# A change to a kernel

A Trainium2 kernel in Tile. Each change is traced through the code before it is run; then its result is given, and at the end why.

## The inputs

From the reference program:

~~~python
D_MODEL = 2048
BATCH = 1
SEQ = 256
DEPTH = 1
HEAD_DIM = 64
N_Q_HEADS = 16
N_KV_HEADS = 2
GQA_GROUP = N_Q_HEADS // N_KV_HEADS
ATTN_WIDTH = N_Q_HEADS * HEAD_DIM
KV_WIDTH = N_KV_HEADS * HEAD_DIM
WINDOW = 128
BLOCK = 128
MIX_WIDTH = D_MODEL
CONV_WIDTH = MIX_WIDTH - ATTN_WIDTH
CONV_GROUP_SIZE = 64
N_CONV_GROUPS = CONV_WIDTH // CONV_GROUP_SIZE
CONV_KERNEL = 31
IN_WIDTH = ATTN_WIDTH + 2 * KV_WIDTH + 2 * CONV_WIDTH
D_FF = 5632
LN_EPS = 1e-5
DEEPNORM_ALPHA = (2.0 * DEPTH) ** 0.25
DEEPNORM_BETA = (8.0 * DEPTH) ** -0.25
ATTN_SCALE = 1.0 / math.sqrt(HEAD_DIM)
kernel_name = "hymba_swa_sink_conformer_conv_macaron_deepnorm"
_drawn_inputs = setup_inputs
def setup_inputs(seed: int = 0) -> dict:
    key = jax.random.key(seed)
    ks = jax.random.split(key, 24)
    L = DEPTH
    nrm = lambda k, shape, s: jax.random.normal(k, shape, jnp.float32) * s
    gain = lambda k, n: 1.0 + nrm(k, (L, n), 0.02)
    return {
        "x": nrm(ks[0], (BATCH, SEQ, D_MODEL), 1.0),
        "ffn1_w_gate": nrm(ks[1], (L, D_MODEL, D_FF), D_MODEL ** -0.5),
        "ffn1_w_up": nrm(ks[2], (L, D_MODEL, D_FF), D_MODEL ** -0.5),
        "ffn1_w_down": nrm(ks[3], (L, D_FF, D_MODEL), D_FF ** -0.5 * DEEPNORM_BETA),
        "ln1_g": gain(ks[4], D_MODEL),
        "ln1_b": nrm(ks[5], (L, D_MODEL), 0.02),
        "w_in": nrm(ks[6], (L, D_MODEL, IN_WIDTH), D_MODEL ** -0.5),
        "b_in": nrm(ks[7], (L, IN_WIDTH), 0.02),
        "attn_sinks": nrm(ks[8], (L, N_Q_HEADS), 0.5),
        "conv_dw_w": nrm(ks[9], (L, CONV_KERNEL, CONV_WIDTH), CONV_KERNEL ** -0.5),
        "conv_dw_b": nrm(ks[10], (L, CONV_WIDTH), 0.02),
        "conv_ln_g": gain(ks[11], CONV_WIDTH),
        "conv_ln_b": nrm(ks[12], (L, CONV_WIDTH), 0.02),
        "w_out": nrm(ks[13], (L, MIX_WIDTH, D_MODEL), MIX_WIDTH ** -0.5 * DEEPNORM_BETA),
        "b_out": nrm(ks[14], (L, D_MODEL), 0.02),
        "ln2_g": gain(ks[15], D_MODEL),
        "ln2_b": nrm(ks[16], (L, D_MODEL), 0.02),
        "ffn2_w_gate": nrm(ks[17], (L, D_MODEL, D_FF), D_MODEL ** -0.5),
        "ffn2_w_up": nrm(ks[18], (L, D_MODEL, D_FF), D_MODEL ** -0.5),
        "ffn2_w_down": nrm(ks[19], (L, D_FF, D_MODEL), D_FF ** -0.5 * DEEPNORM_BETA),
        "ln3_g": gain(ks[20], D_MODEL),
        "ln3_b": nrm(ks[21], (L, D_MODEL), 0.02),
    }
def setup_inputs(seed=0):
    import zlib
    import numpy as np
    out = dict(_drawn_inputs(seed))
    spreads = {}
    factors = {'ln1_g': 2.81,
     'b_in': 6.866,
     'attn_sinks': 48.72,
     'conv_dw_b': 6.252,
     'conv_ln_g': 102.507,
     'conv_ln_b': 102.192,
     'b_out': 29.601,
     'ln2_g': 2.712,
     'ln2_b': 2.874,
     'ln3_g': 23.669,
     'ln3_b': 22.844,
     'ln1_b': 5.714}
    for name, (base, spread) in spreads.items():
        noise = np.random.default_rng([zlib.crc32(name.encode()), seed]).standard_normal(out[name].shape)
        drawn = base * np.exp(spread * noise) if base else spread * noise
        out[name] = __import__('jax').numpy.asarray(drawn.astype(out[name].dtype))
    for name, factor in factors.items():
        out[name] = (out[name] * factor).astype(out[name].dtype)
    return out
~~~

## The kernel

This version passes the check below.

~~~python
import math
from contextlib import ExitStack
import concourse.bass as bass
import concourse.tile as tile
from concourse import mybir
from concourse._compat import with_exitstack
from concourse.masks import make_identity
F32 = mybir.dt.float32
F32R = mybir.dt.float32r
BF16 = mybir.dt.bfloat16
I32 = mybir.dt.int32
AF = mybir.ActivationFunctionType
ALU = mybir.AluOpType
AX = mybir.AxisListType
PSUM = bass.MemoryType.PSUM
P = 128
D = 2048
S = 256
DFF = 5632
KT = D // P
JT = DFF // P
JA = 24
JT0 = 2
NC_ = D // 512
HD = 64
NT = 8
CK = 31
ALPHA = 2.0 ** 0.25
SCALE = 1.0 / math.sqrt(HD)
EPS = 1e-5
NEG = -1e30
RSQRT_SEED = float(0x5F3759DF)
RAW_BUFS = 4
RING = 8
LEAD = 7
SKEW = 6
BC = 6
ORDER = "ccqqccqqccqqcc"
CAP = 4.0
CONV_AT = (1, 3, 1)
HB = 5
FINE = 2
POOL_FIRST = (0, 1, 2, 4)
POOL_SPAN = (20, 84)
POOL_SHARE = (4, 7)
ZB = 5
LN_AT = ((5, 0, 0), (5, 0, 1), (6, 1, 0), (6, 2, 0), (6, 1, 1), (6, 3, 0), (6, 0, 2), (6, 2, 1), (7, 3, 1), (7, 0, 2), (7, 0, 2), (8, 0, 2))
ATT = (1, 1, 2, 2, 4, 6, 7)
ENGINES = {getattr(mybir.EngineType, e) for e in ("PE", "DVE", "Activation", "Pool", "SP")}
class Steps:
    def __init__(self, nc, pool, sources, pooled, xT, x_raw, xcat):
        self.nc, self.pool, self.sources, self.pooled = nc, pool, sources, pooled
        self.xT, self.x_raw, self.xcat = xT, x_raw, xcat
        self.loaded = self.open = self.whole = self.done = self.used = self.now = 0
        self.jobs, self.ready = [], {}
        self.later, self.background, self.backlog = [], None, 0.0
    def get_x(self, k0, nk):
        k = slice(k0, k0 + nk)
        self.nc.sync.dma_start(self.x_raw[:, k], self.xT[:, k, :])
        self.jobs.append((None, self.x_raw[:, k], self.xcat[:, k]))
    def get(self, raw, n, at, width):
        src = self.sources[n // 2][:, (n % 2) * 1024 + at : (n % 2) * 1024 + at + width]
        self.nc.sync.dma_start(raw[:, at : at + width], src)
        self.jobs.append((n, raw[:, at : at + width], at))
    def load(self):
        while self.open < RAW_BUFS and self.loaded < 2 * len(self.sources):
            n = self.loaded
            self.loaded += 1
            self.open += 1
            raw = self.pool.tile([P, 1024], F32, tag="raw", name=f"raw{n}", bufs=RAW_BUFS)
            pieces = 2 if n < FINE else 1
            for q in range(pieces):
                if n < KT // 2:
                    self.get_x(2 * n + q, 2 // pieces)
                self.get(raw, n, q * 512, 1024 // pieces)
            self.jobs.append(("free", None, None))
    def split(self):
        nc = self.nc
        n, raw, at = self.jobs.pop(0)
        if n is None:
            nc.scalar.copy(at[:, :, 0, :], raw)
            nc.vector.tensor_tensor(out=at[:, :, 1, :], in0=raw, in1=at[:, :, 0, :].bitcast(F32), op=ALU.subtract)
        else:
            if n not in self.ready:
                self.ready[n] = [
                    self.pool.tile([P, 1024], F32R, tag=t, name=f"{t}{n}", bufs=RING) for t in ("hi", "lo")
                ]
            cols = slice(at, at + raw.shape[1])
            hi, lo = (t[:, cols] for t in self.ready[n])
            nc.scalar.copy(hi, raw)
            eng = nc.gpsimd if n in self.pooled else nc.vector
            eng.tensor_tensor(out=lo, in0=raw, in1=hi.bitcast(F32), op=ALU.subtract)
            if eng is nc.vector:
                self.vector(1.14)
            if cols.stop == 1024:
                self.whole = n + 1
        while self.jobs and self.jobs[0][0] == "free":
            self.jobs.pop(0)
            self.open -= 1
            self.load()
    def ahead(self, most):
        while most > 0 and self.jobs:
            n = self.jobs[0][0]
            if n is not None and n >= min(self.used + LEAD, self.done + RING):
                break
            self.split()
            most -= 1
    def take(self):
        n = self.used
        self.used += 1
        while n >= self.whole:
            self.split()
        return self.ready.pop(n)
    def release(self):
        self.done += 1
    def at(self, delay, work, after=False):
        self.later.append((self.now + delay, after, work))
    def vector(self, us):
        self.backlog += us
    def tensor(self, us):
        self.backlog = max(0.0, self.backlog - us)
    def step(self, us=2.6):
        self.now += 1
        self.tensor(us)
        for after in (False, True):
            due = [x for x in self.later if x[0] <= self.now and x[1] == after]
            self.later = [x for x in self.later if not (x[0] <= self.now and x[1] == after)]
            for x in due:
                x[2]()
            if not after:
                self.ahead(2)
        if self.background is not None:
            self.background()
@with_exitstack
def hybrid_layer(
    ctx: ExitStack, tc: tile.TileContext, xT, x, wt1, wu1, wd1, win, wout, wt2, wu2, wd2,
    rows, ln_cols, b_in, b_tok, sinks, cw, cpar, out,
):
    nc = tc.nc
    const = ctx.enter_context(tc.tile_pool(name="const", bufs=1))
    small = ctx.enter_context(tc.tile_pool(name="small", bufs=4))
    wpool = ctx.enter_context(tc.tile_pool(name="wpool", bufs=1))
    act = ctx.enter_context(tc.tile_pool(name="act", bufs=1))
    psA = ctx.enter_context(tc.tile_pool(name="psA", bufs=2, space=PSUM))
    psB = ctx.enter_context(tc.tile_pool(name="psB", bufs=3, space=PSUM))
    psC = ctx.enter_context(tc.tile_pool(name="psC", bufs=1, space=PSUM))
    xcat = act.tile([P, KT, 2, S], F32R, tag="xcat", name="xcat0")
    sources = []
    def add_ffn(wt, wu, wd):
        sources.extend(wt[q] for q in range(4))
        for j0, j1 in ((0, JA), (JA, JT)):
            for j in range(max(j0, JT0), j1):
                sources.extend((wu[j, 0], wu[j, 1]))
            for c in range(NC_):
                sources.extend(wd[c, g] for g in range(j0 // 4, j1 // 4))
    add_ffn(wt1, wu1, wd1)
    first = 2 * len(sources)
    sources.extend(win[i] for i in range(26))
    for half in (0, 1):
        for c in range(NC_):
            sources.extend(wout[c, 2 * half + g] for g in range(2))
    second = 2 * len(sources)
    add_ffn(wt2, wu2, wd2)
    pooled = {first + i for i in range(*POOL_SPAN) if i * POOL_SHARE[0] % POOL_SHARE[1] < POOL_SHARE[0]}
    for n in (first, second):
        pooled |= {n + i for i in POOL_FIRST}
    xt = act.tile([P, 2, D], F32, tag="xt", name="xt")
    st = Steps(nc, wpool, sources, pooled, xT, xt.rearrange("p b (k n) -> p (b k) n", n=S), xcat)
    st.load()
    ident = const.tile([P, P], F32, name="ident")
    make_identity(nc, ident)
    ident_b = const.tile([P, P], BF16, name="ident_b")
    nc.gpsimd.tensor_copy(ident_b, ident)
    mask = const.tile([P, 3 * P], BF16, name="mask")
    nc.gpsimd.memset(mask, 0.0)
    for lo_, base, mult, step in ((0, 0, 1, -1), (P, -1, -1, 1), (2 * P, 0, 1, -1)):
        nc.gpsimd.affine_select(
            out=mask[:, lo_ : lo_ + P], in_=mask[:, lo_ : lo_ + P], compare_op=ALU.is_ge,
            fill=NEG, base=base, pattern=[[step, P]], channel_multiplier=mult,
        )
    bias = const.tile([P, 26], F32, name="bias")
    cw_sb = const.tile([P, NT, CK], F32, name="cw_sb")
    cp_sb = const.tile([P, 3, NT], F32, name="cp_sb")
    psink = const.tile([P, NT, 2, 2], F32, name="psink")
    nsink = const.tile([P, NT, 2, 2], F32, name="nsink")
    def load_constants():
        nc.sync.dma_start(bias, b_in)
        nc.sync.dma_start(cw_sb, cw)
        nc.sync.dma_start(cp_sb, cpar)
        nc.sync.dma_start(
            psink, sinks.rearrange("t b h -> (t b h)").partition_broadcast(P).rearrange("p (t b h) -> p t b h", t=NT, b=2)
        )
        nc.gpsimd.tensor_scalar(out=nsink, in0=psink, scalar1=-1.0, scalar2=None, op0=ALU.mult)
    def load_tokens(b):
        nc.sync.dma_start(xt[:, b], x[b * P : (b + 1) * P, :])
        st.at(4, lambda: nc.scalar.mul(xt[:, b], xt[:, b], ALPHA))
    def row_chunk(r, c, name):
        t = act.tile([P, 512], F32, tag="bc", name=name, bufs=BC)
        nc.sync.dma_start(t, rows[r, c * 512 : (c + 1) * 512].partition_broadcast(P))
        return t
    def evacuate(ps, b, c, factor, stats):
        y = xt[:, b, c * 512 : (c + 1) * 512]
        nc.vector.scalar_tensor_tensor(out=y, in0=ps, scalar=factor, in1=y, op0=ALU.mult, op1=ALU.add)
        st.vector(0.6)
        if stats is not None:
            nc.vector.bn_stats(out=stats[b][:, c, :], in_=y)
    def new_stats(name):
        return [small.tile([P, NC_, 6], F32, tag=f"st{b}", name=f"{name}{b}", bufs=1) for b in range(2)]
    def rsqrt(var, y, between=()):
        v = small.tile([P, 1], F32, tag="rs_v", name="rs_v")
        w = small.tile([P, 1], F32, tag="rs_w", name="rs_w")
        t = small.tile([P, 1], F32, tag="rs_t", name="rs_t")
        nc.vector.tensor_scalar(out=v, in0=var, scalar1=EPS, scalar2=None, op0=ALU.add)
        nc.vector.tensor_scalar(
            out=y.bitcast(I32), in0=v.bitcast(I32), scalar1=-0.5, scalar2=RSQRT_SEED,
            op0=ALU.mult, op1=ALU.add,
        )
        nc.vector.tensor_scalar(out=w, in0=v, scalar1=-0.5, scalar2=None, op0=ALU.mult)
        for _ in range(3):
            if between:
                between.pop(0)()
            nc.vector.tensor_scalar(out=t, in0=y, scalar1=y, scalar2=w, op0=ALU.mult, op1=ALU.mult)
            nc.vector.tensor_scalar(out=y, in0=t, scalar1=1.5, scalar2=y, op0=ALU.add, op1=ALU.mult)
    waiting = []
    def norm_to_features(b, stats, par, gcol, xc):
        mv, r = par[:, b, 0:2], par[:, b, 2:3]
        zs, tps = [], []
        def turn(c):
            if c % 2 == 0:
                tps.append(psA.tile([P, 2, 4, P], F32, tag="gu", name=f"tp{b}_{c}"))
            tp = tps[c // 2][:, c % 2]
            for k in range(4):
                nc.tensor.transpose(tp[:, k], zs[c][:, k * P : (k + 1) * P], ident)
        def scale(c):
            tp = tps[c // 2][:, c % 2]
            k4, cols = slice(4 * c, 4 * c + 4), slice(b * P, (b + 1) * P)
            full = zs[c].rearrange("p (k n) -> p k n", k=4)
            for k in range(4):
                g, be = (lnp[:, gcol + n, 4 * c + k : 4 * c + k + 1] for n in range(2))
                nc.scalar.activation(full[:, k], tp[:, k], AF.Identity, scale=g, bias=be)
            nc.scalar.copy(xc[:, k4, 0, cols], full)
            waiting.append(lambda: nc.vector.tensor_tensor(
                out=xc[:, k4, 1, cols], in0=full, in1=xc[:, k4, 0, cols].bitcast(F32), op=ALU.subtract
            ))
        def settle(most=9):
            for _ in range(min(most, len(waiting))):
                waiting.pop(0)()
        nc.vector.bn_aggr(out=mv, in_=stats[b].rearrange("p c s -> p (c s)"))
        rsqrt(mv[:, 1:2], r, waiting)
        settle()
        for c in range(NC_):
            z = act.tile([P, 512], F32, tag="z", name=f"z{b}_{c}", bufs=ZB)
            nc.vector.tensor_scalar(
                out=z, in0=xt[:, b, c * 512 : (c + 1) * 512], scalar1=mv[:, 0:1], scalar2=r,
                op0=ALU.subtract, op1=ALU.mult,
            )
            zs.append(z)
        for n, c, what in LN_AT:
            st.at(n, lambda c=c, what=what: (turn(c) if what == 0 else scale(c) if what == 1 else settle(1)))
    def residuals(par, row, more, eng, start, every):
        def scale():
            for b in range(2):
                nc.vector.tensor_scalar(
                    out=par[:, b, 3:4], in0=par[:, b, 2:3], scalar1=ALPHA, scalar2=None, op0=ALU.mult
                )
        st.at(start, scale)
        for c in range(NC_):
            at = start + 1 + c * every
            def get(c=c, at=at):
                g, be = row_chunk(row, c, f"rg{row}_{c}"), row_chunk(row + 1, c, f"rb{row}_{c}")
                bo = row_chunk(more, c, f"ro{row}_{c}") if more is not None else None
                ys = [xt[:, b, c * 512 : (c + 1) * 512] for b in range(2)]
                work = [lambda: nc.scalar.mul(be, be, ALPHA)]
                if more is not None:
                    work.append(lambda: eng.tensor_tensor(out=be, in0=be, in1=bo, op=ALU.add))
                for b in range(2):
                    work.append(lambda b=b: nc.vector.tensor_scalar(
                        out=ys[b], in0=ys[b], scalar1=par[:, b, 0:1], scalar2=par[:, b, 3:4],
                        op0=ALU.subtract, op1=ALU.mult,
                    ))
                    work.append(lambda b=b: eng.tensor_tensor(out=ys[b], in0=ys[b], in1=g, op=ALU.mult))
                    work.append(lambda b=b: eng.tensor_tensor(out=ys[b], in0=ys[b], in1=be, op=ALU.add))
                for n, x_ in enumerate(work):
                    st.at(2 + n, x_, True)
            st.at(at, get, True)
    def norm_to_rows(b, stats, par, gb, store):
        mv, r = par[:, b, 0:2], par[:, b, 2:3]
        nc.vector.bn_aggr(out=mv, in_=stats[b].rearrange("p c s -> p (c s)"))
        def scaled(c):
            y = xt[:, b, c * 512 : (c + 1) * 512]
            nc.vector.scalar_tensor_tensor(
                out=y, in0=y, scalar=mv[:, 0:1], in1=gb[c][0], op0=ALU.subtract, op1=ALU.mult
            )
        scaled(0)
        rsqrt(mv[:, 1:2], r, [lambda c=c: scaled(c) for c in range(1, NC_)])
        for c in range(NC_):
            y = xt[:, b, c * 512 : (c + 1) * 512]
            nc.vector.scalar_tensor_tensor(out=y, in0=y, scalar=r, in1=gb[c][1], op0=ALU.mult, op1=ALU.add)
            store(b, c, y)
    def mm3(ps, s_hi, s_lo, m_hi, m_lo, start, stop):
        nc.tensor.matmul(ps, s_hi, m_hi, start=start, stop=False)
        nc.tensor.matmul(ps, s_hi, m_lo, start=False, stop=False)
        nc.tensor.matmul(ps, s_lo, m_hi, start=False, stop=stop)
    def token_mm(ps, lhs, k0, t, nk, b, w):
        for q in range(2):
            k = 2 * t + q
            at = (slice(None), k0 + k, slice(b * P, (b + 1) * P))
            n = slice(q * 512, (q + 1) * 512)
            mm3(ps, lhs[0][at], lhs[1][at], w[0][:, n], w[1][:, n], k == 0, k == nk - 1)
    def token_group(xc, skew):
        lhs = (xc[:, :, 0, :], xc[:, :, 1, :])
        ps = [psB.tile([P, 512], F32, tag="acc", name=f"grp{b}") for b in range(2)]
        held = []
        for t in range(skew):
            held.append(st.take())
            token_mm(ps[0], lhs, 0, t, KT, 0, held[t])
            st.step()
        for t in range(skew):
            token_mm(ps[1], lhs, 0, t, KT, 1, held[t])
            st.release()
            st.step()
        for t in range(skew, KT // 2):
            w = st.take()
            for b in range(2):
                token_mm(ps[b], lhs, 0, t, KT, b, w)
            st.release()
            st.step()
        return ps
    def tokens_by(lhs, k0, nk, factor, stats, finish):
        half = nk // 2
        order = [(c, t) for c in range(NC_) for t in range(half)]
        skew = SKEW if finish is not None else 0
        held, sums = [], {}
        for n, (c, t) in enumerate(order):
            if t == 0:
                sums[c] = [psB.tile([P, 512], F32, tag="acc", name=f"acc{b}") for b in range(2)]
            w = st.take()
            token_mm(sums[c][0], lhs, k0, t, nk, 0, w)
            if t == half - 1:
                evacuate(sums[c][0], 0, c, factor, stats)
            if n >= len(order) - skew:
                held.append((c, t, w))
            else:
                token_mm(sums[c][1], lhs, k0, t, nk, 1, w)
                st.release()
            if t == half - 1 and not held:
                evacuate(sums[c][1], 1, c, factor, stats)
            if n == len(order) - 1 and skew:
                finish(0)
            st.step()
        for n, (c, t, w) in enumerate(held):
            token_mm(sums[c][1], lhs, k0, t, nk, 1, w)
            st.release()
            if t == half - 1:
                evacuate(sums[c][1], 1, c, factor, stats)
            if n == skew - 1:
                finish(1)
            st.step()
    def ffn(xc, tag, skew, begun, prepare, finish):
        with tc.tile_pool(name=f"ffn{tag}", bufs=2) as pool:
            for part, (j0, j1) in enumerate(((0, JA), (JA, JT))):
                n = j1 - j0
                hh = pool.tile([P, JA, S], F32R, tag="hh", name=f"hh{part}", bufs=1)
                hl = pool.tile([P, JA, S], F32R, tag="hl", name=f"hl{part}", bufs=1)
                if part == 0:
                    ps = token_group(xc, skew)
                    tp = psA.tile([P, 2, 512], F32, tag="gu", name="tph")
                    hts = []
                    def swiglu(ps=ps, hts=hts, pool=pool):
                        for b in range(2):
                            sl = pool.tile([P, S], F32, tag="sl", name="slt")
                            nc.scalar.activation(sl, ps[b][:, :S], AF.Silu)
                            ht = pool.tile([P, S], F32, tag="hf", name="ht")
                            nc.vector.tensor_tensor(out=ht, in0=sl, in1=ps[b][:, S:], op=ALU.mult)
                            hts.append(ht)
                    def turn(tp=tp, hts=hts, hh=hh, hl=hl):
                        for b in range(2):
                            for i in range(JT0):
                                nc.tensor.transpose(
                                    tp[:, i, b * P : (b + 1) * P], hts[b][:, i * P : (i + 1) * P], ident
                                )
                        nc.scalar.copy(hh[:, :JT0], tp[:, :, :S])
                        nc.vector.tensor_tensor(
                            out=hl[:, :JT0], in0=tp[:, :, :S], in1=hh[:, :JT0].bitcast(F32), op=ALU.subtract
                        )
                    swiglu()
                    st.at(2, turn)
                    begun()
                for j in range(JT0 if part == 0 else 0, n):
                    gu = psA.tile([P, 2, 512], F32, tag="gu", name="gu")
                    parts = []
                    for n4 in range(4):
                        m, h = divmod(n4, 2)
                        parts.append(st.take())
                        for q in range(8):
                            k = 8 * h + q
                            nc.tensor.matmul(
                                gu[:, m, :], parts[n4][0][:, q * P : (q + 1) * P],
                                xc[:, k].rearrange("p a n -> p (a n)"), start=k == 0, stop=False,
                            )
                        st.step(1.8)
                    for n4 in range(4):
                        m, h = divmod(n4, 2)
                        for q in range(8):
                            k = 8 * h + q
                            nc.tensor.matmul(
                                gu[:, m, S:], parts[n4][1][:, q * P : (q + 1) * P], xc[:, k, 0, :],
                                start=False, stop=k == KT - 1,
                            )
                        st.release()
                        if n4 == 1:
                            st.step(1.9)
                    corr = pool.tile([P, 2, S], F32, tag="corr", name="corr")
                    both = pool.tile([P, 2, S], F32, tag="both", name="both")
                    sl = pool.tile([P, S], F32, tag="sl", name="sl")
                    hf = pool.tile([P, S], F32, tag="hf", name="hf")
                    def gate(gu=gu, corr=corr, both=both, sl=sl):
                        nc.scalar.copy(corr, gu[:, :, S:])
                        nc.vector.tensor_tensor(out=both, in0=gu[:, :, :S], in1=corr, op=ALU.add)
                    def swish(both=both, sl=sl, hf=hf):
                        nc.scalar.activation(sl, both[:, 0], AF.Silu)
                        nc.vector.tensor_tensor(out=hf, in0=sl, in1=both[:, 1], op=ALU.mult)
                    def split(j=j, hf=hf, hh=hh, hl=hl):
                        nc.scalar.copy(hh[:, j], hf)
                        nc.vector.tensor_tensor(
                            out=hl[:, j], in0=hf, in1=hh[:, j].bitcast(F32), op=ALU.subtract
                        )
                    gate()
                    st.at(1, swish, True)
                    st.at(2, split, True)
                    st.step(1.9)
                if part == 1:
                    prepare(pool)
                stats = new_stats(f"st{tag}") if part == 1 else None
                tokens_by((hh, hl), 0, n, 0.5, stats, (lambda b: finish(b, stats)) if part == 1 else None)
    def params(name):
        return small.tile([P, 2, 4], F32, tag=name, name=name, bufs=1)
    lnp = const.tile([P, 4, KT], F32, name="lnp")
    const.tile([P, 8], F32, name="fill")
    def begun1():
        load_constants()
        nc.sync.dma_start(lnp, ln_cols)
        for b in range(2):
            st.at(8 + 4 * b, lambda b=b: load_tokens(b))
    x1 = act.tile([P, KT, 2, S], F32R, tag="xcat", name="xcat1")
    par1, par2, par3 = params("par1"), params("par2"), params("par3")
    ffn(xcat, "1", 0, begun1, lambda pool: None, lambda b, s: norm_to_features(b, s, par1, 0, x1))
    x2 = mixer(tc, nc, locals())
    rows3 = []
    def prepare3(pool):
        for c in range(NC_):
            g = pool.tile([P, 512], F32, tag=("corr", "both")[c % 2], name=f"g3{c}")
            nc.sync.dma_start(g, rows[5, c * 512 : (c + 1) * 512].partition_broadcast(P))
            rows3.append((g, row_chunk(6, c, f"b3{c}")))
    def store(b, c, y):
        nc.sync.dma_start(out[b * P : (b + 1) * P, c * 512 : (c + 1) * 512], y)
    ffn(
        x2, "2", SKEW, lambda: residuals(par2, 3, None, nc.vector, 4, 6), prepare3,
        lambda b, s: norm_to_rows(b, s, par3, rows3, store),
    )
def mixer(tc, nc, env):
    act, small, psA, psB, st = env["act"], env["small"], env["psA"], env["psB"], env["st"]
    xt, x1, mm3, tokens_by = env["xt"], env["x1"], env["mm3"], env["tokens_by"]
    bias, cw_sb, cp_sb, nsink, psink = (env[k] for k in ("bias", "cw_sb", "cp_sb", "nsink", "psink"))
    ident, ident_b, mask = env["ident"], env["ident_b"], env["mask"]
    blk = [slice(b * P, (b + 1) * P) for b in range(2)]
    with tc.tile_pool(name="mix", bufs=1) as pool:
        mh = pool.tile([P, 2 * NT, S], F32R, name="mh")
        ml = pool.tile([P, 2 * NT, S], F32R, name="ml")
        cv = pool.tile([P, NT, S], F32, name="cv")
        bk = act.tile([P, 512], F32, tag="bc", name="bk", bufs=BC)
        nc.sync.dma_start(bk, env["b_tok"].partition_broadcast(P))
        grp = env["token_group"](x1, SKEW)
        kvq = pool.tile([P, 2, 512], F32, name="kvq")
        kT = pool.tile([P, S], F32, name="kT")
        qTs = {t: pool.tile([P, S], F32, tag="qT", name="qT", bufs=3) for t in range(2)}
        v = [kvq[:, b, P : 2 * P] for b in range(2)]
        for b in range(2):
            nc.vector.tensor_tensor(out=kvq[:, b], in0=grp[b], in1=bk, op=ALU.add)
        def turn_first():
            tq = psA.tile([P, 2, 512], F32, tag="gu", name="tq")
            for b in range(2):
                for n, col in enumerate((0, 2, 3)):
                    nc.tensor.transpose(
                        tq[:, n // 2, (n % 2) * S + b * P : (n % 2) * S + (b + 1) * P],
                        kvq[:, b, col * P : (col + 1) * P], ident,
                    )
            nc.scalar.copy(kT, tq[:, 0, :S])
            nc.scalar.copy(qTs[0], tq[:, 0, S:])
            nc.scalar.copy(qTs[1], tq[:, 1, :S])
            attend(0)
            st.at(3, lambda: attend(1))
        st.at(1, turn_first)
        env["residuals"](env["par1"], 0, 2, nc.gpsimd, 3, 8)
        def features(ps):
            for half in range(2):
                w = st.take()
                for q in range(8):
                    k = 8 * half + q
                    n = slice(q * P, (q + 1) * P)
                    mm3(ps, w[0][:, n], w[1][:, n], x1[:, k, 0, :], x1[:, k, 1, :], k == 0, k == KT - 1)
                st.release()
                if half == 0:
                    st.step()
        hcs = [pool.tile([P, CK - 1 + S], F32, name=f"hc{i}") for i in range(HB)]
        for hc in hcs:
            nc.gpsimd.memset(hc[:, : CK - 1], 0.0)
        chains, todo = [], []
        def taps():
            while st.backlog < CAP:
                if not chains:
                    if len(todo) < 2:
                        return
                    for u in range(2):
                        i, hc = todo.pop(0)
                        acc = (psB.tile([P, 512], F32, tag="acc", name="conv") if u else env["psC"].tile([P, 512], F32, tag="conv", name="conv"))[:, :S]
                        chains.append([lambda k=k, i=i, hc=hc, acc=acc: tap(k, i, hc, acc) for k in range(CK)])
                for chain in chains[:]:
                    chain.pop(0)()
                    st.vector(0.4)
                    if not chain:
                        chains.remove(chain)
        def tap(k, i, hc, acc):
            if k == 0:
                nc.scalar.activation(
                    acc, hc[:, :S], AF.Identity, scale=cw_sb[:, i, 0:1], bias=cp_sb[:, 0, i : i + 1]
                )
            else:
                nc.vector.scalar_tensor_tensor(
                    out=acc if k < CK - 1 else cv[:, i], in0=hc[:, k : k + S], scalar=cw_sb[:, i, k : k + 1],
                    in1=acc, op0=ALU.mult, op1=ALU.add,
                )
        def glu(i, ps):
            hc = hcs[i % HB]
            sg = pool.tile([P, S], F32, tag="sg", name="sg", bufs=2)
            nc.scalar.activation(sg, ps[:, S:], AF.Sigmoid, bias=bias[:, 18 + i : 19 + i])
            nc.vector.scalar_tensor_tensor(
                out=hc[:, CK - 1 :], in0=ps[:, :S], scalar=bias[:, 10 + i : 11 + i], in1=sg,
                op0=ALU.add, op1=ALU.mult,
            )
            st.vector(0.4)
            todo.append((i, hc))
        spans = [slice(0, P), slice(P, 3 * P)]
        def attend(i):
            qT = qTs.pop(i)
            sc = psA.tile([P, 2, 512], F32, tag="gu", name="sc")
            rows = [slice(h * HD, (h + 1) * HD) for h in range(2)]
            for h in range(2):
                nc.tensor.matmul(sc[:, h, : 3 * P], ident_b, mask, start=True, stop=False)
            for h, r in enumerate(rows):
                nc.tensor.matmul(sc[:, h, :P], qT[r, :P], kT[r, :P], start=False, stop=False)
            for h, r in enumerate(rows):
                nc.tensor.matmul(sc[:, h, P : 3 * P], qT[r, P:], kT[r, :], start=False, stop=True)
            mx = small.tile([P, 2, 2], F32, tag="mx", name="mx")
            nm = small.tile([P, 2, 2], F32, tag="nm", name="nm")
            se = small.tile([P, 2, 2], F32, tag="se", name="se")
            sm = small.tile([P, 2, 2], F32, tag="sm", name="sm")
            pr = pool.tile([P, 2, 3 * P], F32, tag="pr", name="pr", bufs=2)
            pT = pool.tile([P, 2, 3 * P], F32, tag="pT", name="pT", bufs=2)
            tps = []
            st.tensor(1.6)
            def most():
                for b in range(2):
                    nc.vector.tensor_reduce(out=mx[:, b], in_=sc[:, :, spans[b]], axis=AX.X, op=ALU.max)
                nc.vector.scalar_tensor_tensor(
                    out=nm, in0=mx, scalar=-SCALE, in1=nsink[:, i], op0=ALU.mult, op1=ALU.min
                )
                nc.vector.tensor_tensor(out=se, in0=psink[:, i], in1=nm, op=ALU.add)
                st.vector(1.5)
            def exps():
                for h in range(2):
                    for b in range(2):
                        nc.scalar.activation(
                            pr[:, h, spans[b]], sc[:, h, spans[b]], AF.Exp, bias=nm[:, b, h : h + 1], scale=SCALE,
                            accum_out=sm[:, b, h : h + 1],
                        )
                nc.scalar.activation(se, se, AF.Exp)
            def shares():
                nc.vector.tensor_tensor(out=sm, in0=sm, in1=se, op=ALU.add)
                nc.vector.reciprocal(sm, sm)
                st.vector(0.3)
            def divide():
                for h in range(2):
                    for b in range(2):
                        nc.scalar.mul(pr[:, h, spans[b]], pr[:, h, spans[b]], sm[:, b, h : h + 1])
            def turn():
                tp = psA.tile([P, 2, 512], F32, tag="gu", name="tp")
                for h in range(2):
                    for n in range(3):
                        nc.tensor.transpose(
                            tp[:, h, n * P : (n + 1) * P], pr[:, h, n * P : (n + 1) * P], ident
                        )
                nc.scalar.copy(pT, tp[:, :, : 3 * P])
                st.tensor(0.7)
                tps.append(tp)
            def values():
                o = tps[0][:, :, 3 * P :]
                st.tensor(0.9)
                rows = [slice(h * HD, (h + 1) * HD) for h in range(2)]
                for n, (ob, vb, start, stop) in enumerate(((0, 0, True, True), (1, 0, True, False), (1, 1, False, True))):
                    for h, r in enumerate(rows):
                        nc.tensor.matmul(o[r, ob], v[vb][:, r], pT[:, h, n * P : (n + 1) * P], start=start, stop=stop)
            def keep():
                o = tps[0][:, :, 3 * P :]
                m = [x_[:, i].rearrange("p (b n) -> p b n", b=2) for x_ in (mh, ml)]
                nc.scalar.copy(m[0], o)
                nc.vector.tensor_tensor(out=m[1], in0=o, in1=m[0].bitcast(F32), op=ALU.subtract)
                st.vector(0.35)
            for n, (work, after) in zip(
                ATT, ((most, False), (exps, True), (shares, False), (divide, True), (turn, False), (values, False), (keep, False))
            ):
                st.at(n, work, after)
        st.background = taps
        nconv, nq = 0, 2
        for kind in ORDER:
            ps = psB.tile([P, 512], F32, tag="acc", name=f"in_{kind}")
            features(ps[:, :S])
            if kind == "c":
                st.step()
                features(ps[:, S:])
                glu(nconv, ps)
                nconv += 1
                st.step()
            else:
                qTs[nq] = pool.tile([P, S], F32, tag="qT", name="qT", bufs=3)
                nc.scalar.activation(qTs[nq], ps[:, :S], AF.Identity, bias=bias[:, nq : nq + 1])
                st.at(2, lambda i=nq: attend(i))
                nq += 1
                st.step()
        while st.later and any(x_[0] - st.now < 12 for x_ in st.later):
            st.step()
        def channel_norm(b):
            tk = psA.tile([P, 2, 512], F32, tag="gu", name="tk")
            cst = small.tile([P, 2, 6], F32, tag="cst", name="cst")
            mv = small.tile([P, 2], F32, tag="mv", name=f"cmv{b}")
            r = small.tile([P, 1], F32, tag="cr", name=f"cr{b}")
            for i in range(NT):
                nc.tensor.transpose(
                    tk[:, i // 4, (i % 4) * P : (i % 4 + 1) * P], cv[:, i, blk[b]], ident
                )
            def normed():
                for c in range(2):
                    nc.vector.bn_stats(out=cst[:, c], in_=tk[:, c])
                nc.vector.bn_aggr(out=mv, in_=cst.rearrange("p c s -> p (c s)"))
                env["rsqrt"](mv[:, 1:2], r)
                for c in range(2):
                    nc.vector.tensor_scalar(
                        out=cv[:, 4 * c : 4 * c + 4, blk[b]], in0=tk[:, c].rearrange("p (i n) -> p i n", i=4),
                        scalar1=mv[:, 0:1], scalar2=r, op0=ALU.subtract, op1=ALU.mult,
                    )
            def swish():
                zt = psA.tile([P, 2, 512], F32, tag="gu", name="zt")
                for i in range(NT):
                    nc.tensor.transpose(zt[:, i // 4, (i % 4) * P : (i % 4 + 1) * P], cv[:, i, blk[b]], ident)
                for c in range(2):
                    sw = act.tile([P, 4, P], F32, tag="z", name="sw", bufs=ZB)
                    for n in range(4):
                        i = 4 * c + n
                        nc.scalar.activation(
                            sw[:, n], zt[:, c, n * P : (n + 1) * P], AF.Silu,
                            bias=cp_sb[:, 2, i : i + 1], scale=cp_sb[:, 1, i : i + 1],
                        )
                    m = [x_[:, NT + 4 * c : NT + 4 * c + 4, blk[b]] for x_ in (mh, ml)]
                    nc.scalar.copy(m[0], sw)
                    nc.vector.tensor_tensor(out=m[1], in0=sw, in1=m[0].bitcast(F32), op=ALU.subtract)
            st.at(CONV_AT[0], normed)
            st.at(CONV_AT[1], swish)
        def conv_end():
            if chains or todo:
                return taps()
            st.background = None
            channel_norm(0)
            st.at(CONV_AT[2], lambda: channel_norm(1))
        st.background = conv_end
        tokens_by((mh, ml), 0, NT, 1.0, None, None)
        while st.background is not None:
            st.step()
        while any(x_[0] - st.now < 8 for x_ in st.later):
            st.step()
        stats = env["new_stats"]("stm")
        x2 = act.tile([P, KT, 2, S], F32R, tag="xcat", name="xcat2")
        tokens_by(
            (mh, ml), NT, NT, 1.0, stats, lambda b: env["norm_to_features"](b, stats, env["par2"], 2, x2)
        )
    return x2
def _layout(inputs):
    import numpy as np
    f = {k: np.asarray(v) for k, v in inputs.items()}
    x = f["x"][0]
    def cols(w, n):
        return w.reshape(KT, P, n, P).transpose(2, 1, 0, 3).reshape(n, P, KT * P)
    def rows_of(w):
        n = w.shape[0] // (4 * P)
        m = w.shape[1] // 512
        return w.reshape(n, 4, P, m, 512).transpose(3, 0, 2, 1, 4).reshape(m, n, P, 2048)
    def up(g, u):
        return np.stack([cols(g, JT), cols(u, JT)], axis=1)
    def up_tok(g, u):
        return rows_of(np.concatenate([g[:, : JT0 * P], u[:, : JT0 * P]], axis=1))[0]
    heads = np.stack([np.arange(NT), np.arange(NT) + NT], axis=1)
    qcols = (heads.reshape(-1)[:, None] * HD + np.arange(HD)).reshape(-1)
    order = np.concatenate([qcols, np.arange(1024, 3328)])
    w_in, b_in = f["w_in"][0][:, order], f["b_in"][0][order]
    win = cols(w_in, 26)
    seq, nc_, nq = [], 0, 2
    for kind in ORDER:
        if kind == "c":
            seq += [10 + nc_, 18 + nc_]
            nc_ += 1
        else:
            seq.append(nq)
            nq += 1
    first = np.concatenate([np.arange(1024, 1280), np.arange(2 * P)])
    w_out = f["w_out"][0]
    w_out = np.concatenate([w_out[qcols], w_out[1024:]], axis=0)
    return {
        "xT": x.T.reshape(KT, P, S).transpose(1, 0, 2),
        "x": x,
        "wt1": up_tok(f["ffn1_w_gate"][0], f["ffn1_w_up"][0]),
        "wu1": up(f["ffn1_w_gate"][0], f["ffn1_w_up"][0]),
        "wd1": rows_of(f["ffn1_w_down"][0]),
        "win": np.concatenate([rows_of(w_in[:, first])[0], win[seq]]),
        "wout": rows_of(w_out),
        "wt2": up_tok(f["ffn2_w_gate"][0], f["ffn2_w_up"][0]),
        "wu2": up(f["ffn2_w_gate"][0], f["ffn2_w_up"][0]),
        "wd2": rows_of(f["ffn2_w_down"][0]),
        "rows": np.stack([f[k][0] for k in ("ln1_g", "ln1_b", "b_out", "ln2_g", "ln2_b", "ln3_g", "ln3_b")]),
        "ln_cols": np.stack(
            [f[k][0].reshape(KT, P).T for k in ("ln1_g", "ln1_b", "ln2_g", "ln2_b")], axis=1
        ),
        "b_in": b_in.reshape(26, P).T,
        "b_tok": b_in[first],
        "sinks": np.stack([f["attn_sinks"][0].reshape(2, NT).T] * 2, axis=1),
        "cw": f["conv_dw_w"][0].T.reshape(NT, P, CK).transpose(1, 0, 2),
        "cpar": np.stack([f[k][0].reshape(NT, P).T for k in ("conv_dw_b", "conv_ln_g", "conv_ln_b")], axis=1),
    }
def kernel(**inputs):
    import numpy as np
    import concourse.bacc as bacc
    from concourse.bass_utils import run_bass_kernel_spmd as run
    nc = bacc.Bacc("TRN2", target_bir_lowering=False, num_devices=1, dynamic_dma_scratch_size=1024)
    arrays, args = {}, []
    for name, a in _layout(inputs).items():
        a = np.ascontiguousarray(a)
        arrays[f"in_{name}"] = a
        args.append(nc.dram_tensor(f"in_{name}", a.shape, mybir.dt.from_np(a.dtype), kind="ExternalInput").ap())
    args.append(nc.dram_tensor("out_0", (S, D), F32, kind="ExternalOutput").ap())
    with tile.TileContext(nc) as tc:
        with tc.manual_schedule(engines=ENGINES):
            hybrid_layer(tc, *args)
    r = run(nc, [arrays], core_ids=[0])
    return r.results[0]["out_0"].reshape(1, S, D)
~~~

## The check

Each version is built for the chip and then run in the instruction-level simulator with its race detector on. The run must end, and the outputs must be finite and agree with the reference within bounds. A version can fail by a data race, a semaphore race, a deadlock, NaN or inf, wrong values, a read of memory that it has not written, or a refusal by the build. The simulator fills memory that was never written with NaN and refuses most reads of bytes that still belong to an earlier tile. Tile gives a tile its slot at its first write; tiles of one tag take their slots in the order in which the code first writes them, while other ready work may be reordered; a deadlock over slots is found when the kernel is built. The race detector takes semaphore waits and drains, with what follows from them, as order. Queue order serves between TensorE's matmuls and transposes, except in the row-tile case below; on another engine it does not order a compute instruction's write after an earlier compute instruction's read, whatever the distance. It also counts as data races, when nothing orders them, two engines on one PSUM bank and 32-partition quadrant, reads included; two matmuls from different row tiles of one tiling mode into one bank and quadrant; and two Pool instructions in which different Q7 cores both read or both write the same 16 partitions, the cores being counted from each operand's start partition. A wait on an engine's compute instruction covers its earlier compute instructions. Most reads of SBUF or PSUM bytes last written under another tensor's name are refused, padding included.

## Change 1, to the kernel above

~~~diff
--- before.py
+++ after.py
@@ -40,11 +40,11 @@
 CONV_AT = (1, 3, 1)
 HB = 5
 FINE = 2
-POOL_FIRST = (0, 1, 2, 4)
+POOL_FIRST = ()
 POOL_SPAN = (20, 84)
 POOL_SHARE = (4, 7)
 ZB = 5
-LN_AT = ((5, 0, 0), (5, 0, 1), (6, 1, 0), (6, 2, 0), (6, 1, 1), (6, 3, 0), (6, 0, 2), (6, 2, 1), (7, 3, 1), (7, 0, 2), (7, 0, 2), (8, 0, 2))
+LN_AT = ((5, 0, 0), (5, 0, 1), (5, 1, 0), (6, 1, 1), (6, 2, 0), (6, 0, 2), (7, 2, 1), (7, 3, 0), (7, 0, 2), (8, 3, 1), (8, 0, 2), (9, 0, 2))
 ATT = (1, 1, 2, 2, 4, 6, 7)
 ENGINES = {getattr(mybir.EngineType, e) for e in ("PE", "DVE", "Activation", "Pool", "SP")}
 class Steps:
@@ -256,7 +256,7 @@
             )
             zs.append(z)
         for n, c, what in LN_AT:
-            st.at(n, lambda c=c, what=what: (turn(c) if what == 0 else scale(c) if what == 1 else settle(1)))
+            st.at(n, lambda c=c, what=what: (turn(c) if what == 0 else scale(c) if what == 1 else settle(1)), what == 1)
     def residuals(par, row, more, eng, start, every):
         def scale():
             for b in range(2):
~~~

### Trace

1. The diff, in order.
 - `POOL_FIRST = ()`: the low-part subtractions of raw blocks first+0,1,2,4 and second+0,1,2,4 move from `nc.gpsimd` to `nc.vector`. Tags `raw`, `hi`, `lo`.
 - `LN_AT`: new delays for turn, scale and settle of each 512-column chunk. Touches tag `z` (5 slots), tag `gu` (2 slots), `xc` and `waiting`.
 - `st.at(..., what == 1)`: scales now run in the second pass of `step`, after `ahead(2)`.

2. POOL_FIRST. `eng = nc.gpsimd if n in self.pooled else nc.vector` now picks VectorE. Operands are `raw` F32 and `hi.bitcast(F32)`, with output `lo`, all in SBUF, and VectorE already executes this form for other blocks. Only `backlog` grows by 1.14 per piece, and `taps` is not the background yet at the start of the mixer; later `tensor` drains it. Closed.

3. Timeline for block 0. `finish(0)` runs at the last n of `order`, before `st.step()`; call `now` T0. That step gives T0+1. Held items n=0..4 step to T0+6. At n=5 (`n == skew - 1`), `finish(1)` runs with now = T0+6, and the following step gives T0+7.

4. New events for b=0.
 - T0+5, first pass: turn(0), turn(1). Second pass: scale(0), so `waiting` = [lo0].
 - T0+6, first pass: turn(2), settle pops lo0. Second pass: scale(1), so `waiting` = [lo1].
 - T0+7: turn(3), a settle, then scale(2).
 - T0+8: settle, scale(3). T0+9: settle.

5. Does each turn precede its scale, with a live `gu` tile? Chunks 0 and 1 share tile tp0_0, chunks 2 and 3 share tp0_2. turn(1) at 5 precedes scale(1) at 6, turn(2) at 6 precedes scale(2) at 7, and turn(3) at 7 precedes scale(3) at 8. The two slots hold exactly two tiles. Block 1 starts at T0+11, after scale(3) of block 0. Closed by the delays.

6. Is `xc` written before `token_group` reads it? Its first b=0 product is emitted at now = T0+7, t=0, k=0,1: lo0 exists from T0+6. Chunk 1 is read at T0+9 and lo1 is emitted in `finish(1)`. Chunk 2 is read at T0+11, lo2 at T0+8. Chunk 3 is read at t=6, T0+19, lo3 at T0+9. For b=1, with T=T0+6, ps[1] starts at T+7 and lo0 is at T+6; chunk 1 is read at T+9, lo1 at T+7; chunk 2 at T+11, lo2 at T+8; chunk 3 at T+13, lo3 at T+9. No early read here.

7. Are five `z` slots enough when `finish(1)` runs? Block 0 wrote z0_0..z0_3, filling four slots. In `finish(1)`, `rsqrt(mv[:, 1:2], r, waiting)` pops lo1; `settle()` then finds nothing. Next the loop writes z1_0..z1_3 by `nc.vector.tensor_scalar`.
 - z1_0 takes the fifth slot.
 - z1_1 takes z0_0's slot: its last reader lo0 was emitted at T0+6.
 - z1_2 takes z0_1's slot: its last reader lo1 was just emitted.
 - z1_3 needs z0_2's slot. Its readers are turn(2) (emitted), the `scale(2)` copy `nc.scalar.copy(xc[:, k4, 0, cols], full)` and the VectorE lo2 subtraction, which reads `in0=full`. Both of the latter are emitted only after this write, scale(2) at T0+7 and lo2 at T0+8.
 z0_3 is also unread by its scale(3), so no other slot frees.

8. How did the old table meet this? Its scale(2) stood at delay 6, so at T0+6 scale(1) and scale(2) were both emitted and `waiting` = [lo1, lo2]. `rsqrt` popped both, leaving z0_0, z0_1 and z0_2 finished before z1_3. The count of five slots was exact, and the new table misses it by one.

9. Can another order rescue z1_3? `tc.manual_schedule(engines=ENGINES)` names all five engines, including VectorE and ScalarE. VectorE is a strict FIFO queue by the Trainium skill's TensorE page. With z1_3 ahead of lo2 in that order, z1_3 waits for z0_2's release and lo2 waits behind z1_3: a cycle. If the builder hoisted lo2, the slot would free; the name and the engine list speak against that.

10. The same pattern occurs at the mixer's closing `tokens_by`, which uses the same table and SKEW. `norm_to_rows` uses no `z`.

11. Forecast: the pool change, the `gu` slots and the `xc` reads hold. The fault met first is the sixth live `z` demand in the first FFN's `finish(1)`, independent of timing, expected as a slot deadlock found at the build.

Verdict before the run: it deadlocks (chance of passing: 8 in 100).

### Result

The version deadlocked.

~~~text
DeadlockException: Deadlock detected!
Tile raw275_6256 (needed by I-6257, InstDMACopy from kernel.py::63) is waiting for a slot of tag 'raw' of pool 'wpool' (bufs=4); all of that tag's slots are held by raw271_6132, raw272_6144, raw273_6165, raw274_6188.
Tile z1_3_6223 (needed by I-6224, InstTensorScalarPtr from kernel.py::253) is waiting for a slot of tag 'z' of pool 'act' (bufs=5); all of that tag's slots are held by z0_2_6106, z0_3_6108, z1_0_6217, z1_1_6219, z1_2_6221.
If the tiles on a line above must be live at the same time, raise bufs= for their tag or give some of them another tag.
  line 748, in kernel: with tile.TileContext(nc) as tc:
~~~

## Trying a fix

Steps 7 and 8 found it: `z1_3` lacks a slot while `z0_2` is held, with `scale(2)` at delay 7. The `raw275` line is likely a consequence. At delay 6, `finish(1)` can pop both low parts through `rsqrt`; `LN_AT` serves both calls without another slot.

~~~diff
--- before.py
+++ after.py
@@ -45,5 +45,5 @@
 POOL_SHARE = (4, 7)
 ZB = 5
-LN_AT = ((5, 0, 0), (5, 0, 1), (5, 1, 0), (6, 1, 1), (6, 2, 0), (6, 0, 2), (7, 2, 1), (7, 3, 0), (7, 0, 2), (8, 3, 1), (8, 0, 2), (9, 0, 2))
+LN_AT = ((5, 0, 0), (5, 0, 1), (5, 1, 0), (6, 1, 1), (6, 2, 0), (6, 0, 2), (6, 2, 1), (7, 3, 0), (7, 0, 2), (8, 3, 1), (8, 0, 2), (9, 0, 2))
 ATT = (1, 1, 2, 2, 4, 6, 7)
 ENGINES = {getattr(mybir.EngineType, e) for e in ("PE", "DVE", "Activation", "Pool", "SP")}
~~~

At T0+6 the first pass turns chunk 2 and settles lo0; the second emits scale(1) and scale(2). `rsqrt` then pops lo1 and lo2, so z1_1, z1_2 and z1_3 inherit three finished slots. Block 1 still settles lo2 at T+8, before its read at T+11. Space and slot counts stay the same. The exact five-slot fit and a fault hidden by the moved pool work are the remaining risks, both small. Chance of passing: 90 in 100.

The patched version passed the check.

The run confirms that moving `scale(2)` alone to delay 6 is enough, for both calls that read `LN_AT`; the patched version was not run on a chip. It cures the fault and leaves `ZB`, the emptied `POOL_FIRST` and the later pass for scales as the change had them. It gives up only the later delay of that one scale. That the `raw275` wait was a consequence fits the pass, since no line for it was patched.

## Why change 1 failed

A slot returns only after its tile's last use, so that use must not stand behind the slot's next claimant, whether in the claimant's own queue or through work that waits on it. Here the low-part subtraction of `z0_2` stood behind the write of `z1_3` on VectorE. The rule comes from the code and the message. The earlier table protected the loop in `finish(1)`: it had three chunks scaled by T0+6, so the drain inside `rsqrt` left exactly as many finished tiles as the loop had to reclaim.

On a chip. The build stops while the instructions are being ordered, so no program exists and nothing reaches a chip.

The trace in hindsight. The forecast was right. Step 7 decided it by assigning the five slots one by one, and step 8 correctly recounts why the old table just fitted. Step 9 rested partly on a guess about what `manual_schedule` does, since its body is not printed; the deadlock settles that lo2 was not moved ahead of z1_3. Step 10's repeat at the mixer's end was not reached by the failing build; in the patched version the same table serves both calls and passes. The trace did not foresee the `raw` line, which likely follows from the same stalled VectorE queue.

To carry over. When a delay table moves the last readers of a rotating tag's tiles under a manual schedule, list the live tiles at each burst of new first writes and check that no last use of a reused slot's tile has to wait behind its claimant. Where both are on one engine whose order is kept, the last use must be emitted first. A deferred-work list drained at that burst counts only what has been appended by then.
